# Two-layer hybrid of differential attention and gated recurrence with RMS norms

A Trainium2 kernel in Tile, and a series of changes to it. Each change is traced through the code, then its result is given.

Each `dense` call forms one 128-channel block of a projection in two column halves (one range for `outa` and `outb`), with 24 PE matmuls per half over high and low parts of weights and inputs. Weights arrive through `wdma` and are split by `whi` on ScalarE and `wlo` on VectorE or GpSimd, a few blocks ahead. The RMS factor is not applied to the inputs: `sums` reduces the squares, `set_rb` spreads the reciprocal root into `rb` through diagonal tiles `dg` and matmuls, and the evacuations of the projections of normed inputs multiply by `rb`, or by `rc` and `rs` after `scale_rope` has multiplied them by it. Attention and recurrence are generators, advanced by `step()` after each half, so their work is interleaved with the dense matmuls. The code order under `tc.manual_schedule()`, the waits on tile slots and the dependencies between tiles order everything.

## The inputs

The reference program's inputs, by name, type and shape:

~~~text
x_prompt: float32 [1, 512, 1024]
x_sample: float32 [1, 64, 1024]
cache_k: float32 [2, 1, 256, 8, 2, 64]
cache_v: float32 [2, 1, 256, 8, 128]
state_conv: float32 [2, 1, 3, 1024]
state_rnn: float32 [2, 1, 1024]
meta_tokens: float32 [16, 1024]
norm_w: float32 [2, 1024]
w_in: float32 [2, 1024, 8192]
conv_w: float32 [2, 4, 1024]
conv_b: float32 [2, 1024]
w_rg: float32 [2, 8, 128, 128]
b_rg: float32 [2, 1024]
w_ig: float32 [2, 8, 128, 128]
b_ig: float32 [2, 1024]
lru_lambda: float32 [2, 1024]
lambda_q1: float32 [2, 64]
lambda_k1: float32 [2, 64]
lambda_q2: float32 [2, 64]
lambda_k2: float32 [2, 64]
subln_w: float32 [2, 128]
w_proj_rnn: float32 [2, 1024, 1024]
w_proj_att: float32 [2, 1024, 1024]
w_out: float32 [2, 1024, 1024]
final_norm_w: float32 [1024]
~~~

## The kernel

This version passes the check below. Parts that the changes do not touch are left out, as marked.

~~~python
import math
from contextlib import ExitStack
import numpy as np
import concourse.bass as bass
import concourse.tile as tile
from concourse import mybir
from concourse._compat import with_exitstack
import concourse._compat as _compat
def _warn_once_fixed(msg, *args, **kwargs):
    kwargs.pop("level", None)
    pass
_compat.warn_once_per_call_stack = _warn_once_fixed
_compat.log.warn_once_per_call_stack = _warn_once_fixed
try:
    import concourse.bass as _b
    _b.log.warn_once_per_call_stack = _warn_once_fixed
except Exception:
    pass
FT = mybir.dt.float32
FR = mybir.dt.float32r
BF = mybir.dt.bfloat16
I32 = mybir.dt.int32
AF = mybir.ActivationFunctionType
OP = mybir.AluOpType
AX = mybir.AxisListType
D = 1024
DEPTH = 2
NS, NM, NF = 64, 16, 512
T = NS + NM + NF
PAST = 256
NH = 8
KT = 8
EPS = 1e-6
XR, ZR, QO, KO, VO, ZA, GR, GA = [i * 1024 for i in range(8)]
TW = 596
ARENA = 46
POOL_LO = {("Z", 0), ("Z", 1), ("A", 0)}
MASKED = -3.0e38
def f32(ap):
    return ap.bitcast(FT)
def type_segments(l, c0, n):
    bounds = ((0, 64, "S"), (64, 80, "M"), (80, T, "F")) if l == 0 else ((0, 16, "M"), (16, 80, "S"), (80, T, "F"))
    out = []
    for a, b, t in bounds:
        lo, hi = max(a, c0), min(b, c0 + n)
        if lo < hi:
            out.append((lo, hi - lo, t, lo - a))
    return out
CANON = {"S": 0, "M": 64, "F": 80}
def canon_segments(l, c0, n):
    if l == 0:
        return [(c0, n, c0)]
    return [(a, m, CANON[t] + i) for a, m, t, i in type_segments(l, c0, n)]
def order_rnn():
    return ("ga0 ga1 ga2 ga3 ga4 ga5 ga6 ga7 xr0 zr0 xr1 zr1 xr2 zr2 xr3 zr3 xr4 zr4 pa0 pa1 xr5 zr5 pa2 "
            "xr6 zr6 pa3 xr7 zr7 pa4 pa5 pa6 pa7").split()
def block_order(l):
    out = [f"{x}{h}" for h in range(NH) for x in "ABVZ"] + order_rnn()
    for nm in ("gr", "pr") + (("out",) if l < DEPTH - 1 else ("outa", "outb")):
        out += [f"{nm}{j}" for j in range(KT)]
    return out
BLOCKS = [(l, nm) for l in range(DEPTH) for nm in block_order(0)]
@with_exitstack
def tile_kernel(ctx, tc, I, O):
    nc = tc.nc
    V, S, P, PE, SY = nc.vector, nc.scalar, nc.gpsimd, nc.tensor, nc.sync
    ctx.enter_context(tc.manual_schedule())
    def pool(name, **kw):
        return tc.tile_pool(name=name, bufs=1, reuse_waits="tile", **kw)
    cn = ctx.enter_context(pool("cn"))
    wp = ctx.enter_context(pool("wp"))
    sm = ctx.enter_context(pool("sm"))
    ar = ctx.enter_context(pool("ar"))
    dr = ctx.enter_context(tc.tile_pool(name="dr", bufs=1, space=bass.MemoryType.DRAM))
    ps = ctx.enter_context(pool("ps", space=bass.MemoryType.PSUM))
    def blk(name, dt=FT, w=T):
        return ar.tile([128, w], dt, name=name, tag="blk", bufs=ARENA)
    def ps_d():
        return ps.tile([128, 512], FT, name="pd", bufs=2)
    def ps_t():
        return ps.tile([128, 512], FT, name="pt", bufs=3)
    def ps_s():
        return ps.tile([128, 2, 512], FT, name="pss")
    def ps_o():
        return ps.tile([128, 512], FT, name="po")
    def small(name, n, dt=FT, bufs=2):
        return sm.tile([128, n], dt, name=name, bufs=bufs)
    seq, index = [], {}
    def add(key, *loads):
        index[key] = len(seq)
        seq.append(loads)
    for l in range(DEPTH):
        for nm in block_order(l):
# ... lines 94 to 96 left out
    def wdma(n):
        if n < len(seq):
            stg[n] = []
            for src in seq[n]:
                t = wp.tile([128, KT, 128], FT, name="stg", bufs=4)
                SY.dma_start(t, src)
                stg[n].append(t)
    def wparts(piece):
        n, q = divmod(piece, 2)
        k = slice(4 * q, 4 * q + 4)
        yield stg[n][0][:, k], wt[n][0][:, k], wt[n][1][:, k]
    def whi(piece):
        n, q = divmod(piece, 2)
        if n < len(seq):
            if q == 0:
                wt[n] = [wp.tile([128, KT, 128], FR, name=x, bufs=3) for x in ("wh", "wl")]
            for src, hi, lo in wparts(piece):
                S.activation(hi, src, AF.Copy)
    def wlo(piece, E=V):
        if piece < 2 * len(seq):
            for src, hi, lo in wparts(piece):
                E.tensor_tensor(lo, src, f32(hi), op=OP.subtract)
    deferred = []
    def later(f):
        deferred.append(f)
    def flush():
        fs = deferred[:]
        deferred.clear()
        for f in fs:
            f()
    def after_units(n, f):
        later(f if n == 1 else lambda: after_units(n - 1, f))
    active = []
    def step():
        for g in list(active):
            try:
                next(g)
            except StopIteration:
                active.remove(g)
    upto = {}
    def ahead(f, last, *x):
        for i in range(upto[f], last + 1):
            f(i, *x)
        upto[f] = max(upto[f], last + 1)
    def dense(key, xs, evac, cols, hook=None, banks=(ps_d, ps_d)):
        n = index[key]
        single = len(cols) == 1
        ahead(wdma, n + 3 + single)
        wh, wl = wt[n]
        xh, xl = xs
        for hf, (c0, m) in enumerate(cols):
            p = banks[hf]()
            i = 0
            for k in range(KT):
                for a, b in ((wh, xh), (wh, xl), (wl, xh)):
                    PE.matmul(p[:, :m], a[:, k], b[k][:, c0:c0 + m], start=(i == 0), stop=(i == 23))
                    i += 1
            flush()
            if hook:
                hook(hf)
            evac(hf, c0, m, p)
            step()
            if single:
                ahead(whi, 2 * n + 5)
            ahead(wlo, 2 * n + (5 if single else hf + 3), P if (key[1][0], hf) in POOL_LO and key[1][1] != "0" else V)
            ahead(whi, 2 * n + (6 if single else hf + 4))
        del wt[n]
    ALL = [(0, 296), (296, 296)]
    def live(l):
        return ALL if l == 0 else [(16, 288), (304, 288)]
    prm = cn.tile([128, 218], FT, name="prm")
    S.dma_start(prm[:, :16], I["prm"][:, :16])
    ones = cn.tile([128, 128], FT, name="ones")
    V.memset(ones, 1.0)
    xk = [blk("xk") for _ in range(KT)]
    for n in range(2):
        stg[n] = [wp.tile([128, KT, 128], FT, name="stg", bufs=4)]
# ... lines 174 to 180 left out
    ident = cn.tile([128, 128], FT, name="ident")
    SY.dma_start(ident, I["ident"])
    wdma(3)
    rcs = cn.tile([128, 2, T], FT, name="rcs")
    rc, rs = rcs[:, 0], rcs[:, 1]
    rb = cn.tile([128, T], FT, name="rb")
    def load_rope(l, q):
        q.dma_start(rcs, I["rope"][l])
# ... lines 189 to 192 left out
    msk = cn.tile([128, 416], BF, name="msk")
    SY.dma_start(msk, I["msk"])
    MAGIC = 0x5F3759DF
# ... lines 196 to 210 left out
    TILES = [(80 + 128 * i, 128) for i in range(4)] + [(0, 80)]
    def rstd(ss, n=5, E=V):
        v = small("v5", 5)[:, :n]
        E.tensor_scalar(v, ss, 1.0 / D, EPS, op0=OP.mult, op1=OP.add)
        return rsqrt(v, n, E)
    def sums(xs, tiles, p=None, between=None):
        p = p or ps_t()
        for t, (c, n) in enumerate(tiles):
            for i, x in enumerate(xs):
                PE.matmul(p[:n, t:t + 1], x[:, c:c + n], ones[:, 0:1], start=(i == 0), stop=(i == len(xs) - 1))
        full = [t for t, (c, n) in enumerate(tiles) if n == 128]
        assert full == list(range(len(full)))
        if len(full) == len(tiles):
            return rstd(p[:, :len(tiles)], len(tiles))
        ss = small("ssl", 5)[:, :len(tiles)]
        V.memset(ss, 1.0)
        V.tensor_copy(ss[:, :len(full)], p[:, :len(full)])
        for t in range(len(full), len(tiles)):
            n = tiles[t][1]
            V.tensor_copy(ss[:n, t:t + 1], p[:n, t:t + 1])
        if between:
            between()
        return rstd(ss, len(tiles))
    def set_rb(y, E=V, pm=None):
        pf = ps_t()
        pm = (pm or ps_t())[:, 128:208]
        for t, (c, n) in enumerate(TILES):
            dg = sm.tile([128, 128], FT, name="dg", bufs=3)
            E.tensor_scalar(dg[:n, :n], ident[:n, :n], y[:n, t:t + 1], None, op0=OP.mult)
            p = pf[:, 128 * t:128 * t + 128] if t < 4 else pm[:, :n]
            PE.matmul(p, ones[:n, :], dg[:n, :n], start=True, stop=True)
            if t == 1:
                S.activation(rb[:, 80:336], pf[:, :256], AF.Copy)
        S.activation(rb[:, 336:], pf[:, 256:], AF.Copy)
        S.activation(rb[:, :80], pm[:, :80], AF.Copy)
    def scale_rope():
        V.tensor_tensor(rc, rc, rb, op=OP.mult)
        V.tensor_tensor(rs, rs, rb, op=OP.mult)
    hsp = [[I["x"][k] for k in range(KT)], dr.tile([KT, 128, T], FT, name="hsp1")]
    hb = cn.tile([128, 32], FT, name="hb")
    spc = cn.tile([128, 2, 16], FT, name="spc")
    lm = cn.tile([128, 8], FT, name="lm")
    def norm_w(l, j): return prm[:, 8 * l + j:8 * l + j + 1]
    def conv_w(l, k, j): return prm[:, 16 + 32 * l + 8 * k + j:16 + 32 * l + 8 * k + j + 1]
    def conv_b(l, j): return prm[:, 80 + 8 * l + j:80 + 8 * l + j + 1]
    def state_rnn(l, j): return prm[:, 144 + 8 * l + j:144 + 8 * l + j + 1]
    def state_conv(l, k, j): return prm[:, 160 + 24 * l + 8 * k + j:160 + 24 * l + 8 * k + j + 1]
    def half_brg(l, j): return hb[:, 8 * l + j:8 * l + j + 1]
    def half_big(l, j): return hb[:, 16 + 8 * l + j:16 + 8 * l + j + 1]
    def sp_m4(l, j): return spc[:, 0, 8 * l + j:8 * l + j + 1]
    def sp_p2(l, j): return spc[:, 1, 8 * l + j:8 * l + j + 1]
    def neg_lam(l): return lm[:, 4 + l:5 + l]
    def sub_w(l): return lm[:, 6 + l:7 + l]
    lam_init = [0.8 - 0.6 * math.exp(-0.3 * l) for l in range(DEPTH)]
    def parameter_steps():
        yield
        lsc = blk("lsc", w=64)
        for l in range(DEPTH):
            for c in range(2):
                V.scalar_tensor_tensor(lsc, lamin[:, 2 * c, l], 1.0, lamin[:, 2 * c + 1, l], op0=OP.mult, op1=OP.mult,
                                       accum_out=lm[:, 2 * c + l:2 * c + l + 1])
        sp = blk("sp", w=64).rearrange("p (a b) -> p a b", a=4)
        lamb = prm[:, 128:144]
        S.activation(lm[:, 0:4], lm[:, 0:4], AF.Exp)
        S.activation(sp[:, 0], lamb, AF.Abs)
        S.activation(sp[:, 0], sp[:, 0], AF.Exp, scale=-1.0)
        P.tensor_tensor(lm[:, 4:6], lm[:, 2:4], lm[:, 0:2], op=OP.subtract)
        for l in range(DEPTH):
            P.tensor_scalar(lm[:, 4 + l:5 + l], lm[:, 4 + l:5 + l], -lam_init[l], None, op0=OP.add)
            P.tensor_scalar(lm[:, 6 + l:7 + l], prm[:, 208 + l:209 + l], 0.5 * (1.0 - lam_init[l]), None, op0=OP.mult)
        for _ in range(8):
            yield
        V.tensor_scalar(sp[:, 1], sp[:, 0], 2.0, None, op0=OP.add)
        V.reciprocal(sp[:, 1], sp[:, 1])
        V.tensor_tensor(sp[:, 0], sp[:, 0], sp[:, 1], op=OP.mult)
        yield
        V.tensor_tensor(sp[:, 1], sp[:, 0], sp[:, 0], op=OP.mult)
        V.tensor_scalar(sp[:, 2], sp[:, 1], 2.0 / 17, 2.0 / 15, op0=OP.mult, op1=OP.add)
        for c in (13, 11, 9, 7, 5, 3, 1):
            yield
            V.tensor_tensor(sp[:, 2], sp[:, 2], sp[:, 1], op=OP.mult)
            V.tensor_scalar(sp[:, 2], sp[:, 2], 2.0 / c, None, op0=OP.add)
        yield
        V.tensor_tensor(sp[:, 2], sp[:, 2], sp[:, 0], op=OP.mult)
        V.tensor_scalar(sp[:, 3], lamb, -1.0, 0.0, op0=OP.mult, op1=OP.max)
        V.tensor_tensor(sp[:, 2], sp[:, 2], sp[:, 3], op=OP.add)
        yield
        V.tensor_scalar(spc[:, 0], sp[:, 2], -4.0, None, op0=OP.mult)
        V.tensor_scalar(spc[:, 1], sp[:, 2], 2.0, None, op0=OP.mult)
        V.tensor_scalar(hb, prm[:, 96:128], 0.5, None, op0=OP.mult)
    def split(x, c0=0, name="s", hi_in=None, lo_in=None):
        hi, lo = (hi_in or blk)(name + "h", FR), (lo_in or blk)(name + "l", FR)
        S.activation(hi[:, c0:], x[:, c0:], AF.Copy)
        later(lambda: V.tensor_tensor(lo[:, c0:], x[:, c0:], f32(hi[:, c0:]), op=OP.subtract))
        return hi, lo
    hwh, hwl = [blk("hwh", FR) for _ in range(KT)], [blk("hwl", FR) for _ in range(KT)]
    first, second = [ps_d(), ps_d()], ps_s()
    banks = [first, [second[:, 0], second[:, 1]]]
    idle = sm.tile([128, 1], FT, name="idle")
    S.activation(idle, ones[:, :1], AF.Copy)
    po = ps_o()
    for _ in range(10):
        PE.matmul(po[:, :128], ones, ones, start=True, stop=True)
    acc0 = blk("acc")
    for n in range(2):
        wt[n] = [wp.tile([128, KT, 128], FR, name=x, bufs=3) for x in ("wh", "wl")]
    def first_parts(n, k):
        kk = slice(k, k + 2)
        S.activation(wt[n][0][:, kk], stg[n][0][:, kk], AF.Copy)
        V.tensor_tensor(wt[n][1][:, kk], stg[n][0][:, kk], f32(wt[n][0][:, kk]), op=OP.subtract)
    def third_parts():
        wlo(4)
        wlo(5, P)
    for k in range(KT):
        if k % 2 == 0:
            first_parts(0, k)
        S.activation(hwh[k], xk[k], AF.Copy, scale=norm_w(0, k))
        V.scalar_tensor_tensor(hwl[k], xk[k], norm_w(0, k), f32(hwh[k]), op0=OP.mult, op1=OP.subtract)
        if k % 2 == 0:
            first_parts(1, k)
        sq = acc0 if k == 0 else blk("sq")
        S.activation(sq, xk[k], AF.Square)
        if 0 < k < KT - 1:
            P.tensor_tensor(acc0, acc0, sq, op=OP.add)
        if k == KT - 1:
            whi(4)
            whi(5)
            pm0 = ps_t()
            y0 = sums([acc0, sq], TILES, pm0, third_parts)
        for n in range(2):
            for i, (a, b) in enumerate(((0, hwh), (0, hwl), (1, hwh))):
                for hf, (c0, m) in enumerate(ALL):
                    PE.matmul(banks[n][hf][:, :m], wt[n][a][:, k], b[k][:, c0:c0 + m], start=(k == 0 and i == 0),
                              stop=(k == KT - 1 and i == 2))
    xk = None
    del wt[0], wt[1]
    wdma(4)
    upto.update({wdma: 5, wlo: 6, whi: 6})
    def head_steps(l, h, at, shared, QF, KF, kcv, vT, gate, oa):
        AM, qlz, vt, vm = shared
        n_keys = 336 if l == 0 else 320
        kc, cv = kcv[:, :PAST], kcv[:, PAST:].rearrange("p (t e) -> p t e", t=2)
        ks = [at.tile([128, PAST + T], FR, name=f"ks{c}") for c in range(2)]
        qs = [blk(f"qs{c}", FR) for c in range(2)]
        a, b = slice(0, 64), slice(64, 128)
        for c, own in enumerate((a, b)):
            S.activation(ks[c][own, :PAST], kc[own], AF.Copy)
        def cache_lows():
            V.tensor_tensor(ks[0][b, :PAST], kc[a], f32(ks[0][a, :PAST]), op=OP.subtract)
            V.tensor_tensor(ks[1][a, :PAST], kc[b], f32(ks[1][b, :PAST]), op=OP.subtract)
        later(cache_lows)
        yield
        def build(c):
            own, oth = (a, b) if c == 0 else (b, a)
            S.activation(ks[c][own, PAST:], KF[own, :T], AF.Copy)
            S.activation(qs[c][own], QF[own, :T], AF.Copy, scale=0.125)
            S.activation(qs[c][oth], QF[own, :T], AF.Copy, scale=0.125)
            def lows():
                V.tensor_tensor(ks[c][oth, PAST:], KF[own, :T], f32(ks[c][own, PAST:]), op=OP.subtract)
                V.scalar_tensor_tensor(qlz[c][own], QF[own, :T], 0.125, f32(qs[c][own]), op0=OP.mult, op1=OP.subtract)
            later(lows)
        Z = at.tile([128, 2, 5], FT, name="Z", bufs=2)
        ss = at.tile([128, 5], FT, name="ss", bufs=2)
        P.memset(Z, 1.0)
        P.memset(ss, 1.0)
        AT, PT, pcs = {}, {}, {}
        def scores(p, slot, c, q0, nq, k0, n, mask):
            nn = max(n, 256)
            PE.matmul(p[:nq, slot, :nn], qs[c][:, q0:q0 + nq], ks[c][:, k0:k0 + nn], start=True, stop=False)
            if mask == "S":
                PE.matmul(p[:nq, slot, :n], msk[:, :80], msk[:, 80:80 + n], start=False, stop=False)
            PE.matmul(p[:nq, slot, :nn], qlz[c][:, q0:q0 + nq], ks[c][:, k0:k0 + nn], start=False, stop=True)
        def combine(i, nq, n):
            rz = at.tile([128, 1], FT, name="rz", bufs=2)
# ... lines 385 to 393 left out
        def S_step(i, c=None):
            if i < 4:
                q0, nq, k0, n, mask = 80 + 128 * i, 128, PAST + 64, 16 + 128 * (i + 1), "F"
            else:
                q0, nq, k0, n, mask = 0, 80, 0, n_keys, "S" if l == 0 else None
            p = ps_s()
            nm = at.tile([128, 2], FT, name="nm", bufs=2)
            if c is None:
                for cc in range(2):
                    scores(p, cc, cc, q0, nq, k0, n, mask)
                if mask == "F":
                    V.memset(p[:64, :, n - 64:n], MASKED)
                V.tensor_reduce(nm[:nq], p[:nq, :, :n], axis=AX.X, op=OP.max, negate=True)
                for cc in range(2):
                    pcs[i, cc] = blk("P")
                    S.activation(pcs[i, cc][:nq, :n], p[:nq, cc, :n], AF.Exp, bias=nm[:nq, cc:cc + 1],
                                 accum_out=Z[:nq, cc, i:i + 1])
                later(lambda: combine(i, nq, n))
            else:
                scores(p, 0, c, q0, nq, k0, 264, None)
                scores(p, 1, c, q0, nq, k0 + 264, 264, None)
                V.memset(p[:64, 1, 200:264], MASKED)
                V.tensor_reduce(nm[:, :1], p[:, :, :264], axis=AX.XY, op=OP.max, negate=True)
                pcs[i, c] = blk("P")
                S.activation(pcs[i, c][:, :528].rearrange("p (a b) -> p a b", a=2), p[:, :, :264], AF.Exp,
                             bias=nm[:, :1], accum_out=Z[:, c, i:i + 1])
                if c == 1:
                    later(lambda: combine(i, 128, 528))
        def T_step(i):
            n = 128 * (i + 1)
            V.transpose(AB[:, 2 * i * (i + 1):2 * (i + 1) * (i + 2)].rearrange("p a b -> p (a b)"), AT[i][:, 16:16 + n])
        def T_sample():
            A = AT[4]
            pa = ps_t()
            for j in range(3):
                PE.transpose(pa[:, 80 * j:80 * j + 80], A[:80, 128 * j:128 * (j + 1)], ident[:80, :80])
            PT[4] = at.tile([128, 3, 80], FT, name="PT4")
            S.activation(PT[4].rearrange("p a b -> p (a b)"), pa[:, :240], AF.Copy)
        def PV_step(i, p):
            nq = 128 if i < 4 else 80
            if i < 4:
                j0 = i * (i + 1) // 2
                o = p[:, :128]
                PE.matmul(o, PM, vm[:, i], start=True, stop=False)
                for j in range(i + 1):
                    PE.matmul(o, PT[0][:, j0 + j], vt[:, j], start=False, stop=(j == i))
            else:
                t = PT[4]
                for j in range(2):
                    PE.matmul(p[:nq, :128], t[:, j], cv[:, j], start=(j == 0), stop=False)
                PE.matmul(p[:nq, :128], t[:, 2], vt[:, 4], start=False, stop=True)
            S.activation(oraw[:nq, i], p[:nq, :128], AF.Copy)
            sq = at.tile([128, 128], FT, name="sq")
            S.activation(sq[:nq], oraw[:nq, i], AF.Square, accum_out=ss[:nq, i:i + 1])
        build(0)
        yield
        build(1)
        yield
        S_step(3, 0)
        yield
        S_step(3, 1)
        kv = at.tile([128, 19, 32], FT, name="kv")
        kvd = dr.tile([608, 128], FT, name=f"kv{l}{h}")
        V.transpose(kv.rearrange("p a b -> p (a b)"), vT)
        SY.dma_start(O["new_k"][l, h], KF[:, :T])
        SY.dma_start(O["new_v"][l, h], vT[:, :T])
        yield
# ... lines 461 to 466 left out
        AB = at.tile([128, 40, 32], FT, name="AB")
# ... lines 468 to 471 left out
        yield
        SY.dma_start(vt[:, 0:4], kvd[80:T].rearrange("(j p) e -> p j e", p=128))
        SY.dma_start(vt[:80, 4], kvd[:80])
        for i in range(4):
            SY.dma_start(vm[32 * i:32 * i + NM, i], kvd[64:80])
        S_step(4)
        T_step(1)
# ... lines 479 to 481 left out
        PM = at.tile([128, 128], FT, name="PM")
        pm = ps_t()
        PE.transpose(pm[:, :128], AM.rearrange("p a b -> p (a b)"), ident)
        S.activation(PM, pm[:, :128], AF.Copy)
        pd = dr.tile([32, 40, 4, 32], FT, name=f"pd{l}{h}")
        for g in range(4):
            SY.dma_start(pd[:, :, g], AB[32 * g:32 * g + 32])
        T_sample()
        yield
        PT[0] = at.tile([128, 10, 128], FT, name="PT")
        for g in range(4):
            SY.dma_start(PT[0][32 * g:32 * g + 32], pd.rearrange("r (j m) q t -> r j m (q t)", m=4)[:, :, g])
        yield
        yield
        yield
        oraw = at.tile([128, 5, 128], FT, name="oraw")
        P.memset(oraw[64:, 4], 0.0)
        PV_step(3, ps_o())
        PV_step(2, ps_t())
        yield
        PV_step(1, ps_o())
        PV_step(0, ps_t())
        yield
        PV_step(4, ps_t())
        rz0 = at.tile([128, 5], FT, name="rz0", bufs=2)
        V.reciprocal(rz0, Z[:, 0])
        yield
        v = at.tile([128, 5], FT, name="vv", bufs=2)
        P.tensor_tensor(v, ss, rz0, op=OP.mult)
        P.tensor_tensor(v, v, rz0, op=OP.mult)
        P.tensor_scalar(v, v, 1.0 / 128, EPS, op0=OP.mult, op1=OP.add)
        y = rsqrt(v, 5, P)
        P.tensor_tensor(y, y, rz0, op=OP.mult)
        yield
        on = oraw
        P.tensor_tensor(on[:, 0:4], oraw[:, 0:4], y[:, 0:4].unsqueeze(2).to_broadcast([128, 4, 128]), op=OP.mult)
        P.tensor_scalar(on[:80, 4], oraw[:80, 4], y[:80, 4:5], None, op0=OP.mult)
        yield
        yield
        yield
        ob = at.tile([128, 20, 32], FT, name="ob")
        V.transpose(ob.rearrange("p a b -> p (a b)"), on.rearrange("p a b -> p (a b)"))
        yield
        od = dr.tile([32, 20, 4, 32], FT, name=f"od{l}{h}")
# ... lines 526 to 538 left out
    def head(l, h, at, shared, hw, oa, hook, after):
        kcv = at.tile([128, 512], FT, name="kcv", bufs=3)
        SY.dma_start(kcv, I["cache"][l, h])
        vT, zt, zg = [None] * 3
        xc, xs, QK = {}, {}, {}
        def evac_qk(x):
            def evac(hf, c0, m, p):
                if hf == 0:
                    xc[x], xs[x] = blk("xc", w=608), blk("xs")
                for a, n, cc in canon_segments(l, c0, m):
                    V.tensor_tensor(xc[x][:, cc:cc + n], p[:, a - c0:a - c0 + n], rc[:, a:a + n], op=OP.mult)
                    V.tensor_tensor(xs[x][:, cc:cc + n], p[:, a - c0:a - c0 + n], rs[:, a:a + n], op=OP.mult)
                if hf == 1:
                    after_units(1, swap)
            def swap():
                r = blk("xr")
                for g in range(4):
                    SY.dma_start(r[32 * (g ^ 1):32 * (g ^ 1) + 32, :T], xs[x][32 * g:32 * g + 32, :T])
                P.memset(xc[x][:, T:], 0.0)
                def rotated():
                    QK[x] = xc[x]
                    P.tensor_tensor(xc[x][:, :T], xc[x][:, :T], r[:, :T], op=OP.add)
                after_units(1, rotated)
            return evac
        evac_a, evac_b = evac_qk(0), evac_qk(1)
        def evac_v(hf, c0, m, p):
            nonlocal vT
            if hf == 0:
                vT = blk("vT", w=608)
                P.memset(vT[:, T:], 0.0)
            for a, n, cc in canon_segments(l, c0, m):
                V.tensor_tensor(vT[:, cc:cc + n], p[:, a - c0:a - c0 + n], rb[:, a:a + n], op=OP.mult)
        def evac_z(hf, c0, m, p):
            nonlocal zt, zg
            if hf == 0:
                zt, zg = blk("zt"), blk("zg")
            silu(zt, zg, c0, m, p)
        if l == 0 and h == 0:
            def rb_now(hf):
                if hf == 0:
                    set_rb(y0, V, pm0)
                    ahead(whi, 7)
                    ahead(wlo, 6)
                    active.append(parameter_steps())
                else:
                    scale_rope()
            dense((l, f"V{h}"), hw, evac_v, ALL, rb_now, (ps_o, ps_t))
            for i, (c0, m) in enumerate(ALL):
                evac_a(i, c0, m, banks[0][i])
            for i, (c0, m) in enumerate(ALL):
                evac_b(i, c0, m, banks[1][i])
        elif hook:
            held = []
            def hold(hf, c0, m, p):
                held.append((hf, c0, m, p))
            def evac_ab(hf, c0, m, p):
                hold(hf, c0, m, p)
                if hf == 0:
                    after()
                    for x in held[:2]:
                        evac_a(*x)
                else:
                    for x in held[2:]:
                        evac_b(*x)
            dense((l, f"A{h}"), hw, hold, ALL, hook)
            two = ps_s()
            dense((l, f"B{h}"), hw, evac_ab, ALL, None, (lambda: two[:, 0], lambda: two[:, 1]))
            dense((l, f"V{h}"), hw, evac_v, ALL)
        else:
            dense((l, f"A{h}"), hw, evac_a, ALL)
            dense((l, f"B{h}"), hw, evac_b, ALL)
            dense((l, f"V{h}"), hw, evac_v, ALL)
        def evac_zs(hf, *x):
            evac_z(hf, *x)
            if hf == 1:
                active.append(head_steps(l, h, at, shared, QK[0], QK[1], kcv, vT, lambda: zg, oa))
        dense((l, f"Z{h}"), hw, evac_zs, live(l), None, (ps_o, ps_t) if l == 0 and h == 0 else (ps_d, ps_d))
    def silu(zt, zg, c0, m, p):
        cs = slice(c0, c0 + m)
        V.tensor_tensor(zt[:, cs], p[:, :m], rb[:, cs], op=OP.mult)
        S.activation(zg[:, cs], zt[:, cs], AF.Tanh, scale=0.5)
        later(lambda: V.scalar_tensor_tensor(zg[:, cs], zg[:, cs], 1.0, zt[:, cs], op0=OP.add, op1=OP.mult))
    def rnn_steps(l, j, xb, zg, orr, NSt, rp):
        def rblk(name, dt=FT):
            return rp.tile([128, TW], dt, name=name, tag="r", bufs=9)
        gw = rp.tile([128, 2, 128], FT, name="gw", bufs=2)
        SY.dma_start(gw, I["gw"][l, j])
        xc = rblk("xc")
        P.tensor_scalar(xc, xb[:, 0:TW], conv_w(l, 0, j), conv_b(l, j), op0=OP.mult, op1=OP.add)
        P.tensor_copy(NSt[:, 0, j:24:8], xb[:, 528:531])
        P.tensor_copy(NSt[:, 1, j:24:8], xb[:, 595:598])
        for k in range(1, 4):
            yield
            V.scalar_tensor_tensor(xc, xb[:, k:k + TW], conv_w(l, k, j), xc, op0=OP.mult, op1=OP.add)
        yield
        gh = rp.tile([128, 2, 128], FR, name="gh", bufs=2)
        gl = rp.tile([128, 2, 128], FR, name="gl", bufs=2)
# ... lines 636 to 672 left out
        o = orr[j] = rp.tile([128, T], FT, name="or", bufs=4) if j < 4 else blk("or")
        for c, n, t0 in (((0, 64, 531), (64, 528, 0)) if l == 0 else ((16, 64, 531), (80, 512, 16))):
            V.scalar_tensor_tensor(o[:, c:c + n], hs[:, t0:t0 + n], 0.5, zg[:, c:c + n], op0=OP.mult, op1=OP.mult)
    def split_steps(xs, out, c0, name, per=1, elsewhere=()):
        for i in range(KT):
            out[i] = split(xs[i], c0, name, *elsewhere[2 * i:2 * i + 2])
            xs[i] = None
            if i % per == per - 1:
                yield
    hw = (hwh, hwl)
    hook = after = None
    for l in range(DEPTH):
# ... lines 685 to 690 left out
        AM = at.tile([128, 4, 32], FT, name="AM")
        qlz = [at.tile([128, T], FR, name=f"qlz{c}") for c in range(2)]
        vt = at.tile([128, 5, 128], FT, name="vt")
        vm = at.tile([128, 4, 128], FT, name="vm")
# ... lines 695 to 703 left out
        def chains():
            done, since = 0, 99
            while done < KT:
                since += 1
                if ready and since >= 4:
                    active.append(rnn_steps(l, *ready.pop(0), orr, NSt, rp))
                    done, since = done + 1, 0
                yield
        for nm in order_rnn():
            j = int(nm[2:])
            if nm.startswith("ga"):
                def evac(hf, c0, m, p):
                    if hf == 0:
                        tga[j] = blk("tg")
                    cs = slice(c0, c0 + m)
                    V.tensor_tensor(tga[j][:, cs], p[:, :m], rb[:, cs], op=OP.mult)
                    S.activation(tga[j][:, cs], tga[j][:, cs], AF.Tanh, scale=0.5)
                dense((l, nm), hw, evac, live(l))
            elif nm.startswith("pa"):
                if nm == "pa0":
# ... lines 724 to 726 left out
                    oas = None
                def evac(hf, c0, m, p):
                    cs = slice(c0, c0 + m)
                    V.scalar_tensor_tensor(tga[j][:, cs], tga[j][:, cs], 1.0, p[:, :m], op0=OP.add, op1=OP.mult)
                dense((l, nm), oax, evac, live(l))
            elif nm.startswith("xr"):
# ... lines 733 to 736 left out
                for k in range(3):
                    P.tensor_copy(xb[:, 531 + k:532 + k], state_conv(l, k, j))
                def evac(hf, c0, m, p):
                    for a, n, ty, i in type_segments(l, c0, m):
                        V.tensor_tensor(xb[:, base[ty] + i:base[ty] + i + n], p[:, a - c0:a - c0 + n], rb[:, a:a + n],
                                        op=OP.mult)
                dense((l, nm), hw, evac, ALL)
            else:
                zt, zg = None, None
                def evac(hf, c0, m, p):
                    nonlocal_z(hf)
                    silu(zz[0], zz[1], c0, m, p)
                zz = [None, None]
                def nonlocal_z(hf):
                    if hf == 0:
                        zz[0], zz[1] = blk("zt"), blk("zg")
                dense((l, nm), hw, evac, live(l))
                ready.append((j, xb, zz[1]))
            if rp is None and not active:
                ats.close()
                rp = rps.enter_context(pool(f"rp{l}"))
                NSt = rp.tile([128, 2, 32], FT, name="NSt")
                active.append(chains())
                active.append(split_steps(oa, oas, lc0, "oa", 1, [
                    lambda n, dt, i=i: rp.tile([128, T], dt, name=f"{n}{i}") for i in range(3)]))
# ... lines 762 to 764 left out
        for j in range(KT):
            def evac(hf, c0, m, p):
                if hf == 0:
                    tgr[j] = blk("tg")
                cs = slice(c0, c0 + m)
                V.tensor_tensor(tgr[j][:, cs], p[:, :m], rb[:, cs], op=OP.mult)
                S.activation(tgr[j][:, cs], tgr[j][:, cs], AF.Tanh, scale=0.5)
            dense((l, f"gr{j}"), hw, evac, live(l))
            if stage == 0 and not active:
                stage = 1
                SY.dma_start(O["states"][l], NSt)
                active.append(split_steps(orr, ors, lc0, "or", 2, [
                    lambda n, dt: rp.tile([128, TW], dt, name=n, tag="r", bufs=9)[:, :T]] * 8))
# ... lines 778 to 782 left out
        for j in range(KT):
            def evac(hf, c0, m, p):
                if hf == 0:
                    mh.append(blk("mh", FR))
                    ml.append(blk("ml", FR))
                cs = slice(c0, c0 + m)
                x, y = tgr[j], tga[j]
                V.scalar_tensor_tensor(x[:, cs], x[:, cs], 1.0, p[:, :m], op0=OP.add, op1=OP.mult)
                V.tensor_tensor(y[:, cs], x[:, cs], y[:, cs], op=OP.add)
                S.activation(mh[j][:, cs], y[:, cs], AF.Copy, scale=0.5)
                lo = (lambda y, hi, lo: lambda: V.scalar_tensor_tensor(lo, y, 0.5, f32(hi), op0=OP.mult, op1=OP.subtract))(
                    y[:, cs], mh[j][:, cs], ml[j][:, cs])
                later(lo)
# ... lines 796 to 802 left out
        def load_h(part, j):
            if j == KT:
                part, j = part + 1, 0
            if part < (2 if last else 1):
                hos[part, j] = blk("ho")
                c0, m = ((16, 320), (336, 256))[part] if last else (0, T)
                SY.dma_start(hos[part, j][:, c0:c0 + m], hsp[l][j][:, c0:c0 + m])
        load_h(0, 0)
        if not last:
            hwh, hwl = [], []
            for j in range(KT):
                load_h(0, j + 1)
                hn = blk("hn")
                def evac(hf, c0, m, p):
                    place = {"S": 16, "M": 0, "F": 80}
                    for a, n, ty, i in type_segments(0, c0, m):
                        d = place[ty] + i
                        V.tensor_tensor(hn[:, d:d + n], p[:, a - c0:a - c0 + n], hos[0, j][:, a:a + n], op=OP.add)
                    if hf == 0:
                        hwh.append(blk("hwh", FR))
                        hwl.append(blk("hwl", FR))
                    cs = slice(c0, c0 + m)
                    S.activation(hwh[j][:, cs], hn[:, cs], AF.Copy, scale=norm_w(l + 1, j))
                    lo = (lambda lo, x, hi, j: lambda: V.scalar_tensor_tensor(
                        lo, x, norm_w(l + 1, j), f32(hi), op0=OP.mult, op1=OP.subtract))(
                        hwl[j][:, cs], hn[:, cs], hwh[j][:, cs], j)
                    later(lo)
                    if hf == 1:
                        SY.dma_start(hsp[l + 1][j], hn)
                        if j == 0:
                            S.activation(acc, hn, AF.Square)
                        else:
                            sq = blk("sq")
                            S.activation(sq, hn, AF.Square)
                            (P if j < KT - 1 else V).tensor_tensor(acc, acc, sq, op=OP.add)
                dense((l, f"out{j}"), (mh, ml), evac, ALL)
            flush()
            hw = (hwh, hwl)
            yy = []
            def after():
                set_rb(yy[0])
                scale_rope()
            def hook(hf, acc=acc):
                if hf == 0:
                    yy.append(sums([acc], TILES))
        else:
            fin = ctx.enter_context(pool("fin"))
            Y = fin.tile([128, 5, D], FT, name="Y")
            fw = prm[:, 210:218]
            parts = [(16, 320, [(0, 80), (1, 208), (4, 16)]), (336, 256, [(2, 336), (3, 464)])]
            def to_tokens(j, x, tiles):
                p = ps_t()
                for i, (t, c) in enumerate(tiles):
                    n = 64 if t == 4 else 128
                    PE.transpose(p[:n, 128 * i:128 * (i + 1)], x[:, c:c + n], ident)
                t = tiles[0][0]
                S.activation(Y[:, t:t + 2, 128 * j:128 * (j + 1)], p[:, :256].rearrange("p (a b) -> p a b", b=128), AF.Copy)
                if len(tiles) == 3:
                    V.tensor_copy(Y[:64, 4, 128 * j:128 * (j + 1)], p[:64, 256:384])
            def token_step(j, x, tiles):
                to_tokens(j, x, tiles)
                yield
            def scale_out(t, y, i, E, q, c):
                n = 64 if t == 4 else 128
                if E is S:
                    S.activation(Y[:n, t, c], Y[:n, t, c], AF.Copy, scale=y[:n, i:i + 1])
                else:
                    E.tensor_scalar(Y[:n, t, c], Y[:n, t, c], y[:n, i:i + 1], None, op0=OP.mult)
                dst = O["y_prompt"][0, 128 * t:128 * (t + 1), c] if t < 4 else O["y_sample"][0][:, c]
                q.dma_start(dst, Y[:n, t, c])
            def first_out(xs, tiles):
                yield
                y = sums(xs, [(c, 64 if t == 4 else 128) for t, c in tiles])
                yield
                for i, (t, c) in enumerate(tiles):
                    scale_out(t, y, i, V, SY, slice(0, D))
                    yield
            for part, (c0, m, tiles) in enumerate(parts):
                acc = blk("acc")
                xs = [acc]
                for j in range(KT):
                    load_h(part, j + 1)
                    hn, hx = blk("hn"), blk("hx")
                    def evac(hf, c0, m, p):
                        cs = slice(c0, c0 + m)
                        V.tensor_tensor(hn[:, cs], p[:, :m], hos[part, j][:, cs], op=OP.add)
                        V.tensor_scalar(hx[:, cs], hn[:, cs], fw[:, j:j + 1], None, op0=OP.mult)
                        if j == 0:
                            S.activation(acc[:, cs], hn[:, cs], AF.Square)
                        else:
                            sq = blk("sq")
                            S.activation(sq[:, cs], hn[:, cs], AF.Square)
                            if j < KT - 1:
                                P.tensor_tensor(acc[:, cs], acc[:, cs], sq[:, cs], op=OP.add)
                            else:
                                xs.append(sq)
                    dense((l, f"out{'ab'[part]}{j}"), (mh, ml), evac, [(c0, m)])
                    if part == 0 or j < KT - 1:
                        active.append(token_step(j, hx, tiles))
                if part == 0:
                    active.append(first_out(xs, tiles))
            y = sums(xs, [(c, 128) for t, c in tiles])
            to_tokens(KT - 1, hx, tiles)
            for g in range(2):
                c = slice(512 * g, 512 * g + 512)
                scale_out(2, y, 0, V, SY, c)
                scale_out(3, y, 1, S, P, c)
_OUTS = [("y_prompt", (1, 512, 1024)), ("y_sample", (1, 64, 1024)), ("new_k", (DEPTH, NH, 128, T)),
         ("new_v", (DEPTH, NH, 128, T)), ("states", (DEPTH, 128, 2, 32))]
def _constants():
    half = 32
    inv = (np.float32(1.0) / np.power(np.float32(10000.0), np.arange(half, dtype=np.float32) / np.float32(half),
                                      dtype=np.float32)).astype(np.float32)
    pos = np.concatenate([NM + PAST + np.arange(NS), np.arange(NM + NF)]).astype(np.float32)
    ang = (inv[:, None] * pos[None, :]).astype(np.float32)
    rope = np.stack([np.tile(np.cos(ang), (4, 1)), np.tile(np.sin(ang), (4, 1))]).astype(np.float32)
    rope[1].reshape(2, 2, 32, -1)[:, 1] *= np.float32(-1.0)
    order = np.concatenate([np.arange(NS, NS + NM), np.arange(NS), np.arange(NS + NM, T)])
    rope = np.stack([rope, rope[:, :, order]]).transpose(0, 2, 1, 3)
    msk = np.zeros((128, 416), np.float32)
    msk[0, 0:64] = -3.0e38
    msk[1, 64:80] = -3.0e38
    msk[0, 80 + 320:80 + 336] = 1.0
    msk[1, 80:80 + 320] = 1.0
    return {"ident": np.eye(128, dtype=np.float32), "rope": rope, "msk": msk.astype(mybir.dt.np(BF))}
def _layout(inputs):
    x = {k: np.asarray(v) for k, v in inputs.items()}
    def channels(a):
        return a.reshape(-1, 8, 128).transpose(2, 0, 1).reshape(128, -1)
    def block(l, nm):
        j = int(nm[-1])
        src = {"pa": "w_proj_att", "pr": "w_proj_rnn", "ou": "w_out"}.get(nm[:2], "w_in")
        base = {"A": QO, "B": KO, "V": VO, "Z": ZA, "ga": GA, "xr": XR, "zr": ZR, "gr": GR}.get(nm[:-1], 0)
        c = base + 128 * j
        return x[src][l][:, c:c + 128].reshape(KT, 128, 128).transpose(1, 0, 2)
# ... lines 938 to 949 left out
def kernel(**inputs):
# ... lines 951 to 956 left out
    for name, a in data.items():
        a = np.ascontiguousarray(a)
        arrays[f"in_{name}_dram"] = a
        I[name] = nc.dram_tensor(f"in_{name}_dram", a.shape, mybir.dt.from_np(a.dtype), kind="ExternalInput").ap()
    for name, shape in _OUTS:
        O[name] = nc.dram_tensor(f"out_{name}_dram", shape, FT, kind="ExternalOutput").ap()
# ... lines 963 to 975 left out
~~~

## The check

Each version is built for the chip and then run in the instruction-level simulator with its race detector on. The run must end, and the outputs must be finite and agree with the reference within bounds. A version can fail by a data race (a PSUM bank conflict among them), a semaphore race, a deadlock, NaN or inf, wrong values, a read of memory that it has not written, or a refusal by the build. The simulator fills memory that was never written with NaN and refuses most reads of bytes that still belong to an earlier tile. Tile gives a tile its slot at its first write; tiles of one tag take their slots in the order in which the code first writes them, while other ready work may be reordered; a deadlock over slots is found when the kernel is built.

## Change 1, to the kernel above

~~~diff
--- before.py
+++ after.py
@@ -78,9 +78,9 @@
     def ps_d():
         return ps.tile([128, 512], FT, name="pd", bufs=2)
     def ps_t():
-        return ps.tile([128, 512], FT, name="pt", bufs=3)
+        return ps.tile([128, 512], FT, name="pt")
     def ps_s():
-        return ps.tile([128, 2, 512], FT, name="pss")
+        return ps.tile([128, 2, 512], FT, name="pss", bufs=2)
     def ps_o():
         return ps.tile([128, 512], FT, name="po")
     def small(name, n, dt=FT, bufs=2):
@@ -138,7 +138,7 @@
         for i in range(upto[f], last + 1):
             f(i, *x)
         upto[f] = max(upto[f], last + 1)
-    def dense(key, xs, evac, cols, hook=None, banks=(ps_d, ps_d)):
+    def dense(key, xs, evac, cols, hook=None, banks=(ps_d, ps_d), within=None):
         n = index[key]
         single = len(cols) == 1
         ahead(wdma, n + 3 + single)
@@ -151,6 +151,8 @@
                 for a, b in ((wh, xh), (wh, xl), (wl, xh)):
                     PE.matmul(p[:, :m], a[:, k], b[k][:, c0:c0 + m], start=(i == 0), stop=(i == 23))
                     i += 1
+                if within and (hf, k) == (1, 3):
+                    within()
             flush()
             if hook:
                 hook(hf)
@@ -233,15 +235,13 @@
         return rstd(ss, len(tiles))
     def set_rb(y, E=V, pm=None):
         pf = ps_t()
-        pm = (pm or ps_t())[:, 128:208]
+        pm = (pm or ps_o())[:, 128:208]
         for t, (c, n) in enumerate(TILES):
-            dg = sm.tile([128, 128], FT, name="dg", bufs=3)
+            dg = sm.tile([128, 128], FT, name="dg", bufs=5)
             E.tensor_scalar(dg[:n, :n], ident[:n, :n], y[:n, t:t + 1], None, op0=OP.mult)
             p = pf[:, 128 * t:128 * t + 128] if t < 4 else pm[:, :n]
             PE.matmul(p, ones[:n, :], dg[:n, :n], start=True, stop=True)
-            if t == 1:
-                S.activation(rb[:, 80:336], pf[:, :256], AF.Copy)
-        S.activation(rb[:, 336:], pf[:, 256:], AF.Copy)
+        S.activation(rb[:, 80:], pf, AF.Copy)
         S.activation(rb[:, :80], pm[:, :80], AF.Copy)
     def scale_rope():
         V.tensor_tensor(rc, rc, rb, op=OP.mult)
@@ -330,19 +330,18 @@
             first_parts(1, k)
         sq = acc0 if k == 0 else blk("sq")
         S.activation(sq, xk[k], AF.Square)
-        if 0 < k < KT - 1:
-            P.tensor_tensor(acc0, acc0, sq, op=OP.add)
-        if k == KT - 1:
-            whi(4)
-            whi(5)
-            pm0 = ps_t()
-            y0 = sums([acc0, sq], TILES, pm0, third_parts)
+        if k:
+            V.tensor_tensor(acc0, acc0, sq, op=OP.add)
         for n in range(2):
             for i, (a, b) in enumerate(((0, hwh), (0, hwl), (1, hwh))):
                 for hf, (c0, m) in enumerate(ALL):
                     PE.matmul(banks[n][hf][:, :m], wt[n][a][:, k], b[k][:, c0:c0 + m], start=(k == 0 and i == 0),
                               stop=(k == KT - 1 and i == 2))
     xk = None
+    whi(4)
+    whi(5)
+    pm0 = po
+    y0 = sums([acc0], TILES, pm0, third_parts)
     del wt[0], wt[1]
     wdma(4)
     upto.update({wdma: 5, wlo: 6, whi: 6})
@@ -424,27 +423,29 @@
             V.transpose(AB[:, 2 * i * (i + 1):2 * (i + 1) * (i + 2)].rearrange("p a b -> p (a b)"), AT[i][:, 16:16 + n])
         def T_sample():
             A = AT[4]
-            pa = ps_t()
+            pa = ps_o()
             for j in range(3):
                 PE.transpose(pa[:, 80 * j:80 * j + 80], A[:80, 128 * j:128 * (j + 1)], ident[:80, :80])
             PT[4] = at.tile([128, 3, 80], FT, name="PT4")
             S.activation(PT[4].rearrange("p a b -> p (a b)"), pa[:, :240], AF.Copy)
+        def squares(nq, i):
+            sq = at.tile([128, 128], FT, name="sq")
+            S.activation(sq[:nq], oraw[:nq, i], AF.Square, accum_out=ss[:nq, i:i + 1])
         def PV_step(i, p):
             nq = 128 if i < 4 else 80
             if i < 4:
                 j0 = i * (i + 1) // 2
-                o = p[:, :128]
-                PE.matmul(o, PM, vm[:, i], start=True, stop=False)
+                o = p[:, 128 * i:128 * i + 128]
                 for j in range(i + 1):
-                    PE.matmul(o, PT[0][:, j0 + j], vt[:, j], start=False, stop=(j == i))
+                    PE.matmul(o, PT[0][:, j0 + j], vt[:, j], start=False, stop=(i == j == 0))
+                return
             else:
                 t = PT[4]
                 for j in range(2):
                     PE.matmul(p[:nq, :128], t[:, j], cv[:, j], start=(j == 0), stop=False)
                 PE.matmul(p[:nq, :128], t[:, 2], vt[:, 4], start=False, stop=True)
             S.activation(oraw[:nq, i], p[:nq, :128], AF.Copy)
-            sq = at.tile([128, 128], FT, name="sq")
-            S.activation(sq[:nq], oraw[:nq, i], AF.Square, accum_out=ss[:nq, i:i + 1])
+            squares(nq, i)
         build(0)
         yield
         build(1)
@@ -496,11 +497,16 @@
         yield
         oraw = at.tile([128, 5, 128], FT, name="oraw")
         P.memset(oraw[64:, 4], 0.0)
-        PV_step(3, ps_o())
-        PV_step(2, ps_t())
-        yield
-        PV_step(1, ps_o())
-        PV_step(0, ps_t())
+        po = ps_o()
+        PE.matmul(po, PM, vm.rearrange("p i e -> p (i e)"), start=True, stop=False)
+        PV_step(3, po)
+        PV_step(2, po)
+        yield
+        PV_step(1, po)
+        PV_step(0, po)
+        S.activation(oraw[:, 0:4].rearrange("p i e -> p (i e)"), po, AF.Copy)
+        for i in range(4):
+            squares(128, i)
         yield
         PV_step(4, ps_t())
         rz0 = at.tile([128, 5], FT, name="rz0", bufs=2)
@@ -850,8 +856,10 @@
             Y = fin.tile([128, 5, D], FT, name="Y")
             fw = prm[:, 210:218]
             parts = [(16, 320, [(0, 80), (1, 208), (4, 16)]), (336, 256, [(2, 336), (3, 464)])]
+            turn = [ps_o, ps_t]
             def to_tokens(j, x, tiles):
-                p = ps_t()
+                p = turn[0]()
+                turn.reverse()
                 for i, (t, c) in enumerate(tiles):
                     n = 64 if t == 4 else 128
                     PE.transpose(p[:n, 128 * i:128 * (i + 1)], x[:, c:c + n], ident)
@@ -906,7 +914,7 @@
             for g in range(2):
                 c = slice(512 * g, 512 * g + 512)
                 scale_out(2, y, 0, V, SY, c)
-                scale_out(3, y, 1, S, P, c)
+                scale_out(3, y, 1, S, S, c)
 _OUTS = [("y_prompt", (1, 512, 1024)), ("y_sample", (1, 64, 1024)), ("new_k", (DEPTH, NH, 128, T)),
          ("new_v", (DEPTH, NH, 128, T)), ("states", (DEPTH, 128, 2, 32))]
 def _constants():
~~~

The change gives pss two buffers and pt one, puts pm0 in po, and gathers four PV results in one po bank. Two things are to be checked: whether the po slot is free for V's first half while set_rb still has pm0 to write and read, and whether the single start=True matmul over vm leaves all four column ranges correct for the later accumulations.

The ten matmuls into `po = ps_o()` before the loop take the only slot of tag `po`, since the pool has `bufs=1`. With `pm0 = po`, two accesses of that tile remain after `y0 = sums([acc0], TILES, pm0, third_parts)`: in `set_rb` the matmul of t = 4 writes `pm[:, :n]`, and `S.activation(rb[:, :80], pm[:, :80], AF.Copy)` reads it. V0 passes `rb_now` as `hook` and `(ps_o, ps_t)` as banks. Half 0 therefore writes a fresh `po` tile with 24 matmuls, and `hook(hf)` stands behind them.

Under `tc.manual_schedule()` PE keeps the code's order. Half 0's first matmul waits for the slot; the slot waits for the t = 4 matmul and its copy; that matmul stands behind half 0 on PE. Two live tiles share one slot, and the circle closes.

The matmul over `vm` writes 512 fp32 columns, a whole 2 KiB bank. The Trainium skill's "PSUM — Partial Sum Buffer" says that later matmuls without the first flag add where bits are set. All four ranges would accumulate correctly, but the build has already deadlocked at V0.

Verdict: it deadlocks.

Result: the version deadlocked.

~~~text
DeadlockException: Deadlock detected!
Tile po_359 (needed by I-360, InstMatmult from kernel.py::152) is waiting for a slot of tag 'po' (without tag= or offset=, a tile's tag is its name) of pool 'ps' (bufs=1); all of that tag's slots are held by po_143.
If the tiles on a line above must be live at the same time, raise bufs= for their tag or give some of them another tag.
  line 971, in kernel: with tile.TileContext(nc) as tc:
~~~

## Change 2, to the kernel above

~~~diff
--- before.py
+++ after.py
@@ -78,9 +78,9 @@
     def ps_d():
         return ps.tile([128, 512], FT, name="pd", bufs=2)
     def ps_t():
-        return ps.tile([128, 512], FT, name="pt", bufs=3)
+        return ps.tile([128, 512], FT, name="pt")
     def ps_s():
-        return ps.tile([128, 2, 512], FT, name="pss")
+        return ps.tile([128, 2, 512], FT, name="pss", bufs=2)
     def ps_o():
         return ps.tile([128, 512], FT, name="po")
     def small(name, n, dt=FT, bufs=2):
@@ -138,7 +138,7 @@
         for i in range(upto[f], last + 1):
             f(i, *x)
         upto[f] = max(upto[f], last + 1)
-    def dense(key, xs, evac, cols, hook=None, banks=(ps_d, ps_d)):
+    def dense(key, xs, evac, cols, hook=None, banks=(ps_d, ps_d), within=None):
         n = index[key]
         single = len(cols) == 1
         ahead(wdma, n + 3 + single)
@@ -151,6 +151,8 @@
                 for a, b in ((wh, xh), (wh, xl), (wl, xh)):
                     PE.matmul(p[:, :m], a[:, k], b[k][:, c0:c0 + m], start=(i == 0), stop=(i == 23))
                     i += 1
+                if within and (hf, k) == (1, 3):
+                    within()
             flush()
             if hook:
                 hook(hf)
@@ -574,15 +576,21 @@
                 zt, zg = blk("zt"), blk("zg")
             silu(zt, zg, c0, m, p)
         if l == 0 and h == 0:
-            def rb_now(hf):
-                if hf == 0:
-                    set_rb(y0, V, pm0)
+            held = []
+            def rb_now():
+                set_rb(y0, V, pm0)
+                evac_v(*held[0])
+                scale_rope()
+            def hold(*x):
+                held.append(x)
+                if len(held) == 1:
                     ahead(whi, 7)
                     ahead(wlo, 6)
                     active.append(parameter_steps())
                 else:
-                    scale_rope()
-            dense((l, f"V{h}"), hw, evac_v, ALL, rb_now, (ps_o, ps_t))
+                    evac_v(*x)
+            third = ps_s()
+            dense((l, f"V{h}"), hw, hold, ALL, None, (lambda: third[:, 0], lambda: third[:, 1]), rb_now)
             for i, (c0, m) in enumerate(ALL):
                 evac_a(i, c0, m, banks[0][i])
             for i, (c0, m) in enumerate(ALL):
@@ -850,8 +858,10 @@
             Y = fin.tile([128, 5, D], FT, name="Y")
             fw = prm[:, 210:218]
             parts = [(16, 320, [(0, 80), (1, 208), (4, 16)]), (336, 256, [(2, 336), (3, 464)])]
+            turn = [ps_o, ps_t]
             def to_tokens(j, x, tiles):
-                p = ps_t()
+                p = turn[0]()
+                turn.reverse()
                 for i, (t, c) in enumerate(tiles):
                     n = 64 if t == 4 else 128
                     PE.transpose(p[:n, 128 * i:128 * (i + 1)], x[:, c:c + n], ident)
@@ -906,7 +916,7 @@
             for g in range(2):
                 c = slice(512 * g, 512 * g + 512)
                 scale_out(2, y, 0, V, SY, c)
-                scale_out(3, y, 1, S, P, c)
+                scale_out(3, y, 1, S, S, c)
 _OUTS = [("y_prompt", (1, 512, 1024)), ("y_sample", (1, 64, 1024)), ("new_k", (DEPTH, NH, 128, T)),
          ("new_v", (DEPTH, NH, 128, T)), ("states", (DEPTH, 128, 2, 32))]
 def _constants():
~~~

The change gives pss two buffers and pt one, moves set_rb into V's second half with V's banks in third, and alternates po and pt in to_tokens. Two things are to be checked: whether evac_v(*held[0]) reads complete third[:, 0] and rb while third[:, 1] is accumulating, and whether pm0 and pf can both be served by the pt slots inside set_rb.

`third = ps_s()` holds two ranges of 512 fp32, each a 2 KiB bank, and `pss` has two slots, for `second` and `third`. Half 0 puts all 24 matmuls into `third[:, 0]` before `hold` stores it. `within()` runs at `(hf, k) == (1, 3)`, after 12 matmuls into the other bank. `set_rb` writes all of `rb` ahead of `evac_v(*held[0])` in the code, so this read is of complete data.

`ps_t` now has one slot. `pm0 = ps_t()` at `k == KT - 1` takes it with the first matmul of `sums`, and keeps it until `set_rb` has written `pm[:, :n]` for t = 4 and copied it to `rb[:, :80]`. In the same call `pf = ps_t()` needs that slot for its first write, the matmul of t = 0.

That matmul waits for `pm0`; `pm0` waits for the t = 4 matmul, which needs the fifth `dg`. Tag `dg` has `bufs=3`: t = 0, 1 and 2 fill it, and the `dg` of t = 3 waits for the stuck t = 0 matmul to read its own. VectorE and PE both stop, and nothing can free either slot.

Verdict: it deadlocks.

Result: the version deadlocked.

~~~text
DeadlockException: Deadlock detected!
Tile dg_421 (needed by I-422, InstTensorScalarPtr from kernel.py::241) is waiting for a slot of tag 'dg' (without tag= or offset=, a tile's tag is its name) of pool 'sm' (bufs=3); all of that tag's slots are held by dg_411, dg_414, dg_418.
Tile pt_410 (needed by I-413, InstMatmult from kernel.py::243) is waiting for a slot of tag 'pt' (without tag= or offset=, a tile's tag is its name) of pool 'ps' (bufs=1); all of that tag's slots are held by pt_300.
If the tiles on a line above must be live at the same time, raise bufs= for their tag or give some of them another tag.
  line 973, in kernel: with tile.TileContext(nc) as tc:
~~~

## Change 3, to the kernel above

~~~diff
--- before.py
+++ after.py
@@ -138,7 +138,7 @@
         for i in range(upto[f], last + 1):
             f(i, *x)
         upto[f] = max(upto[f], last + 1)
-    def dense(key, xs, evac, cols, hook=None, banks=(ps_d, ps_d)):
+    def dense(key, xs, evac, cols, hook=None, banks=(ps_d, ps_d), within=None):
         n = index[key]
         single = len(cols) == 1
         ahead(wdma, n + 3 + single)
@@ -151,6 +151,8 @@
                 for a, b in ((wh, xh), (wh, xl), (wl, xh)):
                     PE.matmul(p[:, :m], a[:, k], b[k][:, c0:c0 + m], start=(i == 0), stop=(i == 23))
                     i += 1
+                if within and (hf, k) == (1, 3):
+                    within()
             flush()
             if hook:
                 hook(hf)
@@ -235,13 +237,11 @@
         pf = ps_t()
         pm = (pm or ps_t())[:, 128:208]
         for t, (c, n) in enumerate(TILES):
-            dg = sm.tile([128, 128], FT, name="dg", bufs=3)
+            dg = sm.tile([128, 128], FT, name="dg", bufs=5)
             E.tensor_scalar(dg[:n, :n], ident[:n, :n], y[:n, t:t + 1], None, op0=OP.mult)
             p = pf[:, 128 * t:128 * t + 128] if t < 4 else pm[:, :n]
             PE.matmul(p, ones[:n, :], dg[:n, :n], start=True, stop=True)
-            if t == 1:
-                S.activation(rb[:, 80:336], pf[:, :256], AF.Copy)
-        S.activation(rb[:, 336:], pf[:, 256:], AF.Copy)
+        S.activation(rb[:, 80:], pf, AF.Copy)
         S.activation(rb[:, :80], pm[:, :80], AF.Copy)
     def scale_rope():
         V.tensor_tensor(rc, rc, rb, op=OP.mult)
@@ -343,6 +343,10 @@
                     PE.matmul(banks[n][hf][:, :m], wt[n][a][:, k], b[k][:, c0:c0 + m], start=(k == 0 and i == 0),
                               stop=(k == KT - 1 and i == 2))
     xk = None
+    whi(4)
+    whi(5)
+    pm0 = ps_t()
+    y0 = sums([acc0], TILES, pm0, third_parts)
     del wt[0], wt[1]
     wdma(4)
     upto.update({wdma: 5, wlo: 6, whi: 6})
@@ -574,15 +578,20 @@
                 zt, zg = blk("zt"), blk("zg")
             silu(zt, zg, c0, m, p)
         if l == 0 and h == 0:
-            def rb_now(hf):
-                if hf == 0:
-                    set_rb(y0, V, pm0)
+            held = []
+            def rb_now():
+                set_rb(y0, V, pm0)
+                evac_v(*held[0])
+                scale_rope()
+            def hold(*x):
+                held.append(x)
+                if len(held) == 1:
                     ahead(whi, 7)
                     ahead(wlo, 6)
                     active.append(parameter_steps())
                 else:
-                    scale_rope()
-            dense((l, f"V{h}"), hw, evac_v, ALL, rb_now, (ps_o, ps_t))
+                    evac_v(*x)
+            dense((l, f"V{h}"), hw, hold, ALL, None, (ps_o, ps_t), rb_now)
             for i, (c0, m) in enumerate(ALL):
                 evac_a(i, c0, m, banks[0][i])
             for i, (c0, m) in enumerate(ALL):
@@ -906,7 +915,7 @@
             for g in range(2):
                 c = slice(512 * g, 512 * g + 512)
                 scale_out(2, y, 0, V, SY, c)
-                scale_out(3, y, 1, S, P, c)
+                scale_out(3, y, 1, S, S, c)
 _OUTS = [("y_prompt", (1, 512, 1024)), ("y_sample", (1, 64, 1024)), ("new_k", (DEPTH, NH, 128, T)),
          ("new_v", (DEPTH, NH, 128, T)), ("states", (DEPTH, 128, 2, 32))]
 def _constants():
~~~

The change repeats whi(4), whi(5) and the computation of pm0 and y0 after the loop, and runs set_rb inside V's second half. Two things are to be checked: whether acc0 holds the squares of all KT blocks when the later sums([acc0], ...) reads it, and whether wh and wl have slots for the wt[2] tiles that the repeated whi(4) creates.

At k = 0 `sq` is `acc0` itself. The line `if 0 < k < KT - 1:` stays, so GpSimd adds the squares of k = 1 to 6. At k = 7 `sq` is a separate tile, and only `sums([acc0, sq], TILES, pm0, third_parts)` in the loop includes it. The added `sums([acc0], TILES, pm0, third_parts)` reads `acc0` with seven blocks of eight, and rebinds `y0`. `rstd` still divides by D = 1024, so `y0` is too large.

`wh` and `wl` have `bufs=3`: `wt[0]`, `wt[1]` and the first `wt[2]` fill them. The repeated `whi(4)` makes a fourth pair. The last readers of `wt[0]` are the matmuls of k = 7, which stand ahead of it in the code, so a slot comes free. The second `third_parts` fills the new low parts from the same `stg[2]`, and V0's weights are right.

`rb_now` passes the rebound `y0` to `set_rb`. With blocks of equal energy, `rb` grows by sqrt(8/7) = 1.069. `evac_v` multiplies by `rb`, and layer 0's `new_v` leaves the kernel about 7 percent too large.

Verdict: it gives wrong values.

Result: the version gave wrong values.

~~~text
output 0 (1, 512, 1024): relative error 3.130e-01 (under 2e-2 is asked for); farthest at (0, 269, 231): 107.43954467773438 for 32.67782211303711
output 1 (1, 64, 1024): relative error 1.549e-01 (under 2e-2 is asked for); farthest at (0, 9, 515): 17.45673370361328 for -29.577781677246094
output 2 (2, 1, 528, 8, 2, 64): relative error 9.170e-02 (under 2e-2 is asked for); farthest at (1, 0, 500, 3, 1, 53): 6.997698783874512 for 1.5288708209991455
output 3 (2, 1, 528, 8, 128): relative error 9.150e-02 (under 2e-2 is asked for); farthest at (1, 0, 416, 2, 81): 10.861977577209473 for 4.595561981201172
output 4 (2, 1, 3, 1024): relative error 9.767e-02 (under 2e-2 is asked for); farthest at (1, 0, 0, 948): 10.052297592163086 for 12.08799934387207
[cut]
~~~
